# A change to a kernel

A Trainium2 kernel in Tile. Each change is traced through the code before it is run; then its result is given, and at the end why.

## The inputs

From the reference program:

~~~python
D_MODEL = 1024
BATCH = 1
SEQ = 512
DEPTH = 1
HEAD_DIM = 64
MOBA_HEADS = 8
NSA_HEADS = 8
NSA_GROUPS = 2
NSA_HPG = NSA_HEADS // NSA_GROUPS
N_HEADS_TOTAL = MOBA_HEADS + NSA_HEADS
MOBA_WIDTH = MOBA_HEADS * HEAD_DIM
NSA_WIDTH = NSA_HEADS * HEAD_DIM
NSA_KV_WIDTH = NSA_GROUPS * HEAD_DIM
MOBA_BLOCK = 256
MOBA_TOPK = 3
CMP_LEN = 32
CMP_STRIDE = 16
CMP_HIDDEN = 256
SEL_BLOCK = 64
SEL_TOPN = 16
WINDOW = 512
NUM_BUCKETS = 32
MAX_DISTANCE = 1024
Q_CHUNK = 64
EPS = 1e-6
NEG = -1e30
BIG = 1e30
SPLIT_SIZES = (MOBA_WIDTH, MOBA_WIDTH, MOBA_WIDTH, MOBA_WIDTH, NSA_WIDTH, NSA_KV_WIDTH, NSA_KV_WIDTH, NSA_KV_WIDTH, NSA_KV_WIDTH, NSA_KV_WIDTH, NSA_KV_WIDTH, 3 * NSA_HEADS, NSA_WIDTH, 2 * D_MODEL)
IN_WIDTH = sum(SPLIT_SIZES)
kernel_name = 'hybrid_moba_nsa_gated_block'
_drawn_inputs = setup_inputs
def setup_inputs(seed: int = 0) -> dict:
    key = jax.random.key(seed)
    ks = jax.random.split(key, 19)
    def normal(k, shape, s):
        return jax.random.normal(k, shape, jnp.float32) * s
    def gain(k, shape):
        return 1.0 + 0.1 * jax.random.normal(k, shape, jnp.float32)
    L = DEPTH
    flat = CMP_LEN * HEAD_DIM
    return {
        'x': normal(ks[0], (BATCH, SEQ, D_MODEL), 1.0),
        'norm_w': gain(ks[1], (L, D_MODEL)),
        'w_in': normal(ks[2], (L, D_MODEL, IN_WIDTH), D_MODEL ** -0.5),
        'q_norm_a': gain(ks[3], (L, HEAD_DIM)),
        'k_norm_a': gain(ks[4], (L, HEAD_DIM)),
        'q_norm_b': gain(ks[5], (L, HEAD_DIM)),
        'k_norm_cmp': gain(ks[6], (L, HEAD_DIM)),
        'k_norm_sel': gain(ks[7], (L, HEAD_DIM)),
        'k_norm_win': gain(ks[8], (L, HEAD_DIM)),
        'cmp_pos_k': normal(ks[9], (L, CMP_LEN, HEAD_DIM), 0.1),
        'cmp_w1_k': normal(ks[10], (L, flat, CMP_HIDDEN), flat ** -0.5),
        'cmp_w2_k': normal(ks[11], (L, CMP_HIDDEN, HEAD_DIM), CMP_HIDDEN ** -0.5),
        'cmp_pos_v': normal(ks[12], (L, CMP_LEN, HEAD_DIM), 0.1),
        'cmp_w1_v': normal(ks[13], (L, flat, CMP_HIDDEN), flat ** -0.5),
        'cmp_w2_v': normal(ks[14], (L, CMP_HIDDEN, HEAD_DIM), CMP_HIDDEN ** -0.5),
        'rel_bias': normal(ks[15], (NUM_BUCKETS, N_HEADS_TOTAL), 0.5),
        'w_branch_a': normal(ks[16], (L, MOBA_WIDTH, D_MODEL), MOBA_WIDTH ** -0.5),
        'w_branch_b': normal(ks[17], (L, NSA_WIDTH, D_MODEL), NSA_WIDTH ** -0.5),
        'w_out': normal(ks[18], (L, D_MODEL, D_MODEL), D_MODEL ** -0.5),
    }
def setup_inputs(seed=0):
    import zlib
    import numpy as np
    out = dict(_drawn_inputs(seed))
    spreads = {}
    factors = {'norm_w': 3.103,
     'q_norm_a': 8.0,
     'k_norm_a': 8.0,
     'q_norm_b': 8.0,
     'k_norm_cmp': 8.0,
     'k_norm_sel': 8.0,
     'k_norm_win': 8.0,
     'cmp_pos_k': 8.0,
     'cmp_pos_v': 7.002}
    for name, (base, spread) in spreads.items():
        noise = np.random.default_rng([zlib.crc32(name.encode()), seed]).standard_normal(out[name].shape)
        drawn = base * np.exp(spread * noise) if base else spread * noise
        out[name] = jnp.asarray(drawn.astype(out[name].dtype))
    for name, factor in factors.items():
        out[name] = (out[name] * factor).astype(out[name].dtype)
    return out
~~~

## The kernel

This version passes the check below.

~~~python
from contextlib import ExitStack
import numpy as np
import concourse.bass as bass
import concourse.tile as tile
from concourse import mybir
from concourse._compat import with_exitstack
F32 = mybir.dt.float32
F32R = mybir.dt.float32r
AF = mybir.ActivationFunctionType
ALU = mybir.AluOpType
AX = mybir.AxisListType
S = 512
D = 1024
DH = 64
P = 128
NT = S // P
KT = D // P
NEG = -1e30
EPS = 1e-6
TW = 640
C32 = 32
CMPH = 256
COFF, NCST = {}, 0
for _n, _w in (("ident", P), ("ii", DH), ("cmask", NT * C32), ("rowv", NT), ("hmask", 4), ("pos", 32), ("w2", 256)):
    COFF[_n] = (NCST, _w)
    NCST += _w
POFF = [0, 128, 384, 768]
WT = 560
NATT = 26
NST = 11
NRAW = 6
RATIO = 1.1
QA, KA_, VA, ZA, QB, KC, VC, KSL, VSL, KWN, VWN, GB, ZB, GM = (
    0, 512, 1024, 1536, 2048, 2560, 2688, 2816, 2944, 3072, 3200, 3328, 3352, 3864)
def tok_pieces():
    r = lambda a, n: list(range(a, a + n))
    d = {f"qk{p}": r(QA + 128 * p, 128) + r(KA_ + 128 * p, 128) for p in range(4)}
    d.update({f"v{i}": r(VA + 256 * i, 256) for i in range(2)})
    d.update({f"qb{i}": r(QB + 256 * i, 256) for i in range(2)})
    d["kb"] = r(KSL, 128) + r(KWN, 128) + r(GB, 24)
    d["vb"] = r(VSL, 128) + r(VWN, 128)
    return d
def chan_pieces():
    out = {"kc": KC, "vc": VC}
    for j in range(4):
        out[f"za{j}"] = ZA + 128 * j
        out[f"zb{j}"] = ZB + 128 * j
    for j in range(16):
        out[f"gm{j}"] = GM + 128 * j
    return out
def tok_layout():
    lay, n = {}, 0
    for name, cols in tok_pieces().items():
        lay[name] = (n, KT // 2, len(cols))
        n += KT // 2
    return lay, n
@with_exitstack
def hybrid_kernel(ctx: ExitStack, tc: tile.TileContext, x, norm_w, wtok, wchan, gains, w1,
                  relone, wbr, wout, consts, out):
    nc = tc.nc
    cp = ctx.enter_context(tc.tile_pool(name="cp", bufs=1))
    wp = ctx.enter_context(tc.tile_pool(name="wp", bufs=6))
    pg = ctx.enter_context(tc.tile_pool(name="pg", bufs=2, space=bass.MemoryType.PSUM))
    pss = ctx.enter_context(tc.tile_pool(name="pss", bufs=2, space=bass.MemoryType.PSUM))
    pst = ctx.enter_context(tc.tile_pool(name="pst", bufs=2, space=bass.MemoryType.PSUM))
    pso = ctx.enter_context(tc.tile_pool(name="pso", bufs=1, space=bass.MemoryType.PSUM))
    psm = ctx.enter_context(tc.tile_pool(name="psm", bufs=1, space=bass.MemoryType.PSUM))
    drp = ctx.enter_context(tc.tile_pool(name="drp", bufs=1, space=bass.MemoryType.DRAM))
    ctx.enter_context(tc.manual_schedule(engines={mybir.EngineType.PE}))
    uid = [0]
    def nm(s):
        uid[0] += 1
        return f"{s}{uid[0]}"
    hi_engine = [0]
    def load_w(src, n, engines="PAP"):
        raw = wp.tile([P, WT], F32, name=nm("wr"), tag="wraw", bufs=NRAW)
        nc.sync.dma_start(out=raw[:, :n], in_=src)
        hi = wp.tile([P, WT], F32R, name=nm("wh"), tag="whi")
        lo = wp.tile([P, WT], F32R, name=nm("wl"), tag="wlo")
        e = engines[hi_engine[0] % len(engines)]
        hi_engine[0] += 1
        if e == "P":
            nc.gpsimd.tensor_scalar(hi[:, :n], raw[:, :n], 1.0, 1.0, op0=ALU.mult, op1=ALU.mult)
        elif e == "A":
            nc.scalar.copy(hi[:, :n], raw[:, :n])
        else:
            nc.vector.tensor_copy(hi[:, :n], raw[:, :n])
        nc.vector.tensor_sub(lo[:, :n], raw[:, :n], hi[:, :n].bitcast(F32))
        return hi, lo
    def load_ws(srcs, n, w, engines="PAP"):
        r = []
        for src in srcs:
            hi, lo = load_w(src, n, engines)
            r += [(hi[:, k:k + w], lo[:, k:k + w]) for k in range(0, n, w)]
        return r
    def mm3(dst, sts, mvs):
        n = len(sts)
        cost = dst.shape[-1] * 0.4217 * 3
        for k in range(n):
            (sh, sl), (mh, ml) = sts[k], mvs[k]
            nc.tensor.matmul(dst, sh, mh, start=(k == 0), stop=False)
            nc.tensor.matmul(dst, sh, ml, start=False, stop=False)
            nc.tensor.matmul(dst, sl, mh, start=False, stop=(k == n - 1))
            yield cost
    hh = cp.tile([P, KT, S], F32R, name="hh")
    hl = cp.tile([P, KT, S], F32R, name="hl")
    mhalf = cp.tile([P, 8], F32, name="mhalf")
    nc.gpsimd.memset(mhalf, -0.5)
    cst = cp.tile([P, NCST], F32, name="cst")
    gn = cp.tile([P, 6, DH], F32, name="gn")
    rel = cp.tile([32, 16], F32, name="rel")
    identr = cp.tile([P, P], F32R, name="identr")
    def cview(name):
        o, n = COFF[name]
        return cst[:, o:o + n]
    ident = cview("ident")
    ii = cview("ii")
    cmask = cview("cmask").rearrange("p (b c) -> p b c", b=NT)
    rowv = cview("rowv")
    hmask = cview("hmask")
    pos = cview("pos").rearrange("p (k i) -> p k i", k=2)
    w2t = cview("w2").rearrange("p (k a d) -> p k a d", k=2, a=2)
    def rsqrt_mean(dst, ss, n, w, parts=P):
        nc.vector.tensor_scalar(ss, ss, 1.0 / n, EPS, op0=ALU.mult, op1=ALU.add)
        nc.gpsimd.tensor_tensor(dst, ss, mhalf[:parts, :w], op=ALU.pow)
    ap_ = ctx.enter_context(tc.tile_pool(name="att", bufs=NATT))
    sp = ctx.enter_context(tc.tile_pool(name="sp", bufs=2))
    def att(name, dt=F32R):
        return ap_.tile([P, 512], dt, name=nm(name), tag="a")
    xts = [[att("x", F32) for _ in range(2)] for _ in range(NT)]
    def load_x(t):
        for i in range(2):
            nc.sync.dma_start(out=xts[t][i], in_=x[t * P:(t + 1) * P, i * 512:(i + 1) * 512])
    load_x(0)
    nc.sync.dma_start(out=ident, in_=consts[:, :P])
    nw = sp.tile([P, D], F32, name="nw", tag="P")
    nc.sync.dma_start(out=nw, in_=bass.AP(tensor=norm_w.tensor, offset=norm_w.offset, ap=[[0, P], [1, D]]))
    load_x(1)
    nc.vector.tensor_copy(identr, ident)
    def x_norm(t):
        ss = sp.tile([P, 2], F32, name=nm("xss"), tag="xss", bufs=4)
        for i in range(2):
            sq = sp.tile([P, 512], F32, name=nm("xsq"), tag="sb", bufs=3)
            nc.scalar.activation(sq, xts[t][i], AF.Square, accum_out=ss[:, i:i + 1])
        rr = sp.tile([P, 1], F32, name=nm("xr"), tag="xr", bufs=4)
        nc.vector.tensor_add(ss[:, 0:1], ss[:, 0:1], ss[:, 1:2])
        rsqrt_mean(rr, ss[:, 0:1], D, 1)
        for i in range(2):
            nc.vector.scalar_tensor_tensor(xts[t][i], xts[t][i], rr, nw[:, i * 512:(i + 1) * 512],
                                           op0=ALU.mult, op1=ALU.mult)
    def x_turn(t):
        for g in range(2):
            pt = (pst if g else pss).tile([P, 4, P], F32, name=nm("pxt"), tag="t" if g else "s")
            for k in range(4):
                nc.tensor.transpose(pt[:, k, :], xts[t][g][:, k * P:(k + 1) * P], ident)
            hs = hh[:, 4 * g:4 * g + 4, t * P:(t + 1) * P]
            nc.scalar.copy(hs, pt)
            nc.vector.tensor_sub(hl[:, 4 * g:4 * g + 4, t * P:(t + 1) * P], pt, hs.bitcast(F32))
    padz = []
    for i in range(1):
        a = cp.tile([P, 2, 2 * P], F32R, name=f"padz{i}")
        nc.vector.tensor_scalar_mul(a[:, :, 0:P], ident.unsqueeze(1).to_broadcast([P, 2, P]), 0.0)
        padz.append(a)
    kcs = cp.tile([P, 2, 256], F32R, name="kcs")
    for i in range(2):
        nc.vector.tensor_scalar_mul(kcs[:, i, 64:192], ident, 0.0)
        nc.vector.tensor_scalar_mul(kcs[:, i, 192:256], ident[:, :64], 0.0)
    gate = cp.tile([P, 24, NT], F32, name="gate")
    tlay, _ = tok_layout()
    cnames = list(chan_pieces())
    def gemm_tok(name, emit, before=None):
        i0, nt, n = tlay[name]
        ws = load_ws([wtok[i0 + i][:, :2 * n] for i in range(nt)], 2 * n, n)
        for t in range(NT):
            if before:
                before(t)
            ps = pg.tile([P, 512], F32, name=nm("pgt"), tag="g")
            yield from mm3(ps[:, :n], [(hh[:, k, t * P:(t + 1) * P], hl[:, k, t * P:(t + 1) * P])
                                       for k in range(KT)], ws)
            emit(t, ps)
    def gemm_chan(name, emit):
        c = cnames.index(name)
        ws = load_ws([wchan[c, i] for i in range(2)], 512, P)
        ps = pg.tile([P, 512], F32, name=nm("pgc"), tag="g")
        yield from mm3(ps, ws, [(hh[:, k, :], hl[:, k, :]) for k in range(KT)])
        emit(ps)
    def norm_split(dst, ps, g0, g1=None):
        raw = sp.tile([P, 4, DH], F32, name=nm("nraw"), tag="nraw", bufs=4)
        nc.scalar.copy(raw, ps.rearrange("p (h d) -> p h d", h=4))
        xn = sp.tile([P, 4, DH], F32, name=nm("nxn"), tag="nxn", bufs=4)
        nc.scalar.activation(xn, raw, AF.Square)
        ss = sp.tile([P, 4], F32, name=nm("nss"), tag="nss", bufs=4)
        nc.vector.reduce_sum(ss, xn, axis=AX.X)
        r = sp.tile([P, 4], F32, name=nm("nr"), tag="nr", bufs=4)
        rsqrt_mean(r, ss, DH, 4)
        nc.vector.tensor_mul(xn, raw, r.unsqueeze(2).to_broadcast([P, 4, DH]))
        if g1 is None:
            nc.gpsimd.tensor_mul(xn, xn, gn[:, g0, :].unsqueeze(1).to_broadcast([P, 4, DH]))
        else:
            for i, g in enumerate((g0, g1)):
                nc.gpsimd.tensor_mul(xn[:, 2 * i:2 * i + 2, :], xn[:, 2 * i:2 * i + 2, :],
                                     gn[:, g, :].unsqueeze(1).to_broadcast([P, 2, DH]))
        split(dst, xn)
    def split(dst, src):
        nc.scalar.copy(dst[:, :, 0, :], src)
        nc.vector.tensor_sub(dst[:, :, 1, :], src, dst[:, :, 0, :].bitcast(F32))
    def hl4(t):
        return t.rearrange("p (h s d) -> p h s d", s=2, d=DH)
    toks = {}
    def proj_norm(name, g0, g1=None, before=None):
        toks[name] = [None] * NT
        def emit(t, ps):
            toks[name][t] = att(name)
            norm_split(hl4(toks[name][t]), ps[:, :256], g0, g1)
            if name == "kb":
                e = sp.tile([P, 24], F32, name=nm("ge"), tag="ge")
                nc.scalar.activation(e, ps[:, 256:280], AF.Exp, scale=-1.0)
                nc.vector.tensor_scalar_add(e, e, 1.0)
                nc.vector.reciprocal(gate[:, :, t], e)
        yield from gemm_tok(name, emit, before)
        done.add(name)
    def proj_v(name):
        toks[name] = [None] * NT
        def emit(t, ps):
            toks[name][t] = att(name)
            split(hl4(toks[name][t]), ps[:, :256].rearrange("p (h d) -> p h d", d=DH))
        yield from gemm_tok(name, emit)
        done.add(name)
    rtab = drp.tile([16, TW], F32, name="rtab")
    btab = [drp.tile([4, P, S], F32, name=f"btab{i}") for i in range(4)]
    def bias_rows():
        oh = sp.tile([32, S], F32, name="oh", tag="gmt", bufs=3)
        nc.sync.dma_start(out=oh, in_=relone[:, 16:])
        ps = psm.tile([P, 512], F32, name="pR", tag="m")
        nc.tensor.matmul(ps[:16, :], rel, oh, start=True, stop=True)
        rt = sp.tile([16, TW], F32, name="rt", tag="P")
        nc.gpsimd.memset(rt[:, S:], NEG)
        nc.vector.tensor_copy(rt[:, :S], ps[:16, :])
        nc.sync.dma_start(out=rtab, in_=rt)
        yield 870
    def skew_bias(i):
        base = rtab[4 * i:4 * i + 1, :]
        nc.sync.dma_start(out=btab[i], in_=bass.AP(tensor=base.tensor, offset=base.offset + P - 1,
                                                   ap=[[TW, 4], [-1, P], [1, S]]))
    def load_bias(h):
        T = sp.tile([P, S], F32, name=nm("T"), tag="T")
        nc.sync.dma_start(out=T, in_=btab[h // 4][h % 4])
        return T
    def compress_w(kv):
        box = []
        yield from gemm_chan("kc" if kv == 0 else "vc", box.append)
        ps = box[0]
        X = sp.tile([P, 2, 256], F32, name=nm("X"), tag="sb", bufs=3)
        for g in range(2):
            for l in range(2):
                src = ps[g * 64:(g + 1) * 64, :].rearrange("p (j l) -> p l j", l=2)[:, l, :]
                if l == 0:
                    nc.scalar.copy(X[0:64, g, :], src)
                else:
                    nc.vector.tensor_copy(X[64:128, g, :], src)
        XW = sp.tile([P, 16, 2, C32], F32, name=nm("XW"), tag="P")
        nc.gpsimd.memset(XW[:, :, :, 31:32], 0.0)
        for g in range(2):
            v = X[:, g, :].rearrange("p (c i) -> p i c", i=8)
            for i8 in range(2):
                eng = nc.vector if i8 else nc.gpsimd
                eng.tensor_tensor(XW[:, 8 * i8:8 * i8 + 8, g, 0:31], v[:, :, i8:i8 + 31],
                                  pos[:, kv, 8 * i8:8 * i8 + 8].unsqueeze(2).to_broadcast([P, 8, 31]), op=ALU.add)
        st = []
        for q in range(4):
            xs = att("xs")
            split(xs.rearrange("p (i s c) -> p i s c", s=2, c=64),
                  XW[:, 4 * q:4 * q + 4].rearrange("p i g c -> p i (g c)"))
            st += [xs[:, i * P:(i + 1) * P] for i in range(4)]
        return st
    def compress_h(kv, st):
        hps = pg.tile([P, 512], F32, name=nm("hps"), tag="g")
        for q in range(8):
            ws = load_ws([w1[kv, q]], 512, 256)
            for i in range(2):
                c = 2 * q + i
                nc.tensor.matmul(hps[:, :256], st[c], ws[i][0], start=(c == 0), stop=False)
                nc.tensor.matmul(hps[:, :256], st[c], ws[i][1], start=False, stop=(c == 15))
                yield 216
        hs = sp.tile([P, CMPH], F32, name=nm("hs"), tag="c1")
        nc.scalar.copy(hs, hps[:, :256])
        return hs
    def compress_g(hs):
        u = psm.tile([P, 512], F32, name=nm("pu"), tag="m")
        for a in range(2):
            nc.tensor.matmul(u[:, a * 64:(a + 1) * 64], hs[:, a * P:(a + 1) * P], ii, start=True, stop=True)
        u = u[:, :P]
        t1 = sp.tile([P, P], F32, name=nm("gt"), tag="c2")
        nc.scalar.activation(t1, u, AF.Square)
        nc.vector.tensor_scalar(t1, t1, 0.044715, 1.0, op0=ALU.mult, op1=ALU.add)
        nc.vector.tensor_mul(t1, t1, u)
        nc.scalar.activation(t1, t1, AF.Tanh, scale=0.7978845608028654)
        nc.vector.scalar_tensor_tensor(t1, t1, 1.0, u, op0=ALU.add, op1=ALU.mult)
        return t1
    def compress_k2(G):
        ps = psm.tile([P, 512], F32, name="pk2", tag="m")
        for a in range(2):
            nc.tensor.matmul(ps[:64, :64], G[:, a * 64:(a + 1) * 64], w2t[:, 0, a, :], start=(a == 0), stop=(a == 1))
        kr = sp.tile([64, DH], F32, name="kr", tag="c4", bufs=1)
        nc.vector.tensor_scalar_mul(kr, ps[:64, :64], 0.5)
        sq = sp.tile([64, DH], F32, name="ksq", tag="c5", bufs=1)
        ss = sp.tile([64, 1], F32, name="kss", tag="nss", bufs=4)
        nc.scalar.activation(sq, kr, AF.Square, accum_out=ss)
        r = sp.tile([64, 1], F32, name="kr1", tag="nr", bufs=4)
        rsqrt_mean(r, ss, DH, 1, 64)
        nc.vector.scalar_tensor_tensor(kr, kr, r, gn[:64, 3, :], op0=ALU.mult, op1=ALU.mult)
        kh = sp.tile([64, 2, DH], F32R, name="kh", tag="c6", bufs=1)
        nc.scalar.copy(kh[:, 0, :], kr)
        nc.vector.tensor_sub(kh[:, 1, :], kr, kh[:, 0, :].bitcast(F32))
        return kh
    def compress_k3(kh):
        pt = psm.tile([P, 512], F32R, name="pkt", tag="m")
        nc.tensor.transpose(pt[:, :64], kh.rearrange("p s d -> p (s d)"), identr[:64, :64])
        nc.scalar.copy(kcs[:, 0, :64], pt[:, :64].bitcast(F32))
        nc.vector.tensor_copy(kcs[0:64, 1, :64], pt[64:128, :64].bitcast(F32))
        nc.scalar.copy(kcs[64:128, 1, :64], pt[0:64, :64].bitcast(F32))
        done.add("cmpk")
    vz = []
    def compress_v2(t1):
        G = sp.tile([P, 4, 4, C32], F32, name="Gv", tag="sb", bufs=3)
        nc.vector.tensor_copy(G, t1.rearrange("p (q c) -> p q c", c=C32).unsqueeze(2).to_broadcast([P, 4, 4, C32]))
        ps = psm.tile([P, 512], F32, name="pv2", tag="m")
        for g in range(2):
            for a in range(2):
                nc.tensor.matmul(ps[:, g * 64:(g + 1) * 64], G[:, 2 * a + g].rearrange("p r c -> p (r c)"),
                                 w2t[:, 1, a, :], start=(a == 0), stop=(a == 1))
        vr = sp.tile([P, 2, DH], F32, name="vr", tag="c8", bufs=1)
        nc.vector.tensor_scalar_mul(vr, ps[:, :P].rearrange("p (g d) -> p g d", g=2), 0.5)
        vh = sp.tile([P, 2, 2, DH], F32R, name="vh", tag="c9", bufs=1)
        split(vh, vr)
        for g in range(2):
            vz.append(att("vz"))
            for i in range(4):
                nc.vector.tensor_scalar_mul(vz[g][:, i * P:(i + 1) * P],
                                            vh[:, g].rearrange("p s d -> p (s d)").bitcast(F32), hmask[:, i:i + 1])
        done.add("cmpv")
    def stack(srcs, pool, tag):
        pt = pool.tile([P, 512], F32R, name=nm("pq"), tag=tag)
        for t in range(NT):
            nc.tensor.transpose(pt[:, t * P:(t + 1) * P], srcs[t], identr)
        return pt
    def heads(name, i):
        return [toks[name][t][:, i * P:(i + 1) * P] for t in range(NT)]
    def q_stack(srcs):
        pt = stack(srcs, psm, "m")
        qs = sp.tile([P, S], F32R, name=nm("qs"), tag="st", bufs=NST)
        nc.scalar.copy(qs, pt.bitcast(F32))
        return qs
    def k_stack(srcs):
        pt = stack(srcs, pst, "t")
        ks = sp.tile([P, S], F32R, name=nm("ks"), tag="st", bufs=NST)
        kx = sp.tile([P, S], F32R, name=nm("kx"), tag="st", bufs=NST)
        nc.scalar.copy(ks, pt.bitcast(F32))
        nc.vector.tensor_copy(kx[0:64, :], pt[64:128, :].bitcast(F32))
        nc.scalar.copy(kx[64:128, :], pt[0:64, :].bitcast(F32))
        return ks, kx
    npz = [0]
    class Unit:
        def __init__(u, q, ks, v, T, gate, first, last, before=None, after=None):
            u.q, u.ks, u.v, u.T, u.gate = q, ks, v, T, gate
            u.first, u.last, u.before, u.after = first, last, before, after
        def start(u):
            u.pb = sp.tile([P, 1280], F32, name=nm("P"), tag="P")
            u.st = sp.tile([P, 3, NT], F32, name=nm("sst"), tag="sst", bufs=3)
        def qk(u, b):
            qs, (ks, kx), st = u.q(), u.ks(), u.st
            L = P * (b + 1)
            n = max(L, 256)
            sps = pss.tile([P, 512], F32, name=nm("sps"), tag="s")
            nc.tensor.matmul(sps[:, :n], qs[:, b * P:(b + 1) * P], ks[:, :n], start=True, stop=False)
            nc.tensor.matmul(sps[:, :n], qs[:, b * P:(b + 1) * P], kx[:, :n], start=False, stop=True)
            sb = sp.tile([P, S], F32, name=nm("sb"), tag="sb", bufs=3)
            nc.vector.tensor_tensor_reduce(sb[:, :L], sps[:, :L], u.T()[:, S - L:], scale=-1.0, scalar=3e38,
                                           op0=ALU.add, op1=ALU.min, accum_out=st[:, 0, b:b + 1])
            pv = u.pb[:, POFF[b]:POFF[b] + L]
            nc.scalar.activation(pv, sb[:, :L], AF.Exp, bias=st[:, 0, b:b + 1], scale=-1.0,
                                 accum_out=st[:, 1, b:b + 1])
            nc.vector.reciprocal(st[:, 2, b:b + 1], st[:, 1, b:b + 1])
            g = 1.0 if u.gate is None else u.gate[:, b:b + 1]
            nc.gpsimd.tensor_scalar(pv, pv, st[:, 2, b:b + 1], g, op0=ALU.mult, op1=ALU.mult)
            return n * 0.4217 * 2
        def tr(u, kb):
            pt = pst.tile([P, 512], F32, name=nm("pt"), tag="t")
            for b in range(kb, NT):
                nc.tensor.transpose(pt[:, (b - kb) * P:(b - kb + 1) * P],
                                    u.pb[:, POFF[b] + kb * P:POFF[b] + (kb + 1) * P], ident)
            w = S - kb * P
            if kb < 3:
                ph = wh = sp.tile([P, S], F32R, name=nm("ph"), tag="ph", bufs=3)[:, :w]
                pl = wl = sp.tile([P, S], F32R, name=nm("pl"), tag="pl", bufs=3)[:, :w]
            else:
                z = padz[0]
                npz[0] += 1
                ph, pl, wh, wl = z[:, 0, P:], z[:, 1, P:], z[:, 0, :], z[:, 1, :]
            nc.scalar.copy(ph, pt[:, :w])
            nc.vector.tensor_sub(pl, pt[:, :w], ph.bitcast(F32))
            u.p = getattr(u, "p", {})
            u.p[kb] = wh, wl
            return (4 - kb) * 109
        def pv(u, kb):
            if kb == 0:
                if u.first:
                    O[0] = pso.tile([P, 512], F32, name=nm("O"), tag="o")
            wh, wl = u.p[kb]
            n = wh.shape[-1]
            st = u.first and kb == 0
            nc.tensor.matmul(O[0][:, S - n:], u.v()[kb], wh, start=st, stop=False)
            nc.tensor.matmul(O[0][:, S - n:], u.v()[kb], wl, start=False,
                             stop=(u.last and kb == 3 and not u.before))
            c = n * 0.4217 * 2
            if kb == 3 and u.last:
                if u.before:
                    u.before(O[0])
                    c += 432
                u.after(O[0])
            return c
    O = [None]
    done = set()
    ys = {}
    zs = {}
    yhl = {}
    def o_out(O, m, h):
        c = (m, h // 2)
        row = 64 * (h % 2)
        if row == 0:
            ys[c] = att("ys", F32)
        tmp = sp.tile([DH, S], F32, name=nm("ot"), tag="gmt", bufs=3)
        nc.scalar.copy(tmp, O[64:128, :])
        nc.vector.tensor_add(ys[c][row:row + 64, :], O[0:64, :], tmp)
        if row:
            done.add(("y",) + c)
            y_try(c)
    def y_try(c):
        if ("y",) + c in done and c in zs:
            nc.gpsimd.tensor_mul(ys[c], ys[c], zs[c])
    def moba_units():
        us = []
        for h in range(8):
            p, i = h // 2, h % 2
            box = {}
            def pre(h=h, p=p, i=i, box=box):
                yield ("need", f"qk{p}")
                yield ("need", f"v{h // 4}")
                box["q"] = q_stack(heads(f"qk{p}", i))
                yield 224
                box["k"] = k_stack(heads(f"qk{p}", 2 + i))
                box["T"] = load_bias(h)
                yield 224
            u = Unit(lambda box=box: box["q"], lambda box=box: box["k"], lambda h=h: heads(f"v{h // 4}", h % 4),
                     lambda box=box: box["T"], None, True, True, None, lambda o, h=h: o_out(o, "a", h))
            us.append((pre, u))
        return us
    def nsa_units(g):
        us = []
        box = {"q": []}
        def pre0():
            for n in ("kb", "vb", f"qb{g}", "cmpk", "cmpv"):
                yield ("need", n)
            sc = sp.tile([P, 4, NT, C32], F32, name=nm("sc"), tag="sb", bufs=3)
            box["sc"] = sc
            box["k"] = []
            for br in range(2):
                box["k"].append(k_stack(heads("kb", 2 * br + g)))
                yield 224
            for i in range(4):
                q = q_stack(heads(f"qb{g}", i))
                box["q"].append(q)
                yield 224
            for i in range(4):
                q = box["q"][i]
                for b2 in range(2):
                    sps = pss.tile([P, 2, 256], F32, name=nm("scp"), tag="s")
                    for b in range(2):
                        bs = slice((2 * b2 + b) * P, (2 * b2 + b + 1) * P)
                        nc.tensor.matmul(sps[:, b, :], q[:, bs], kcs[:, 0], start=True, stop=False)
                        nc.tensor.matmul(sps[:, b, :], q[:, bs], kcs[:, 1], start=False, stop=True)
                    nc.vector.tensor_add(sc[:, i, 2 * b2:2 * b2 + 2, :], sps[:, :, g * C32:(g + 1) * C32],
                                         cmask[:, 2 * b2:2 * b2 + 2, :])
                    yield 440
            m = sp.tile([P, 16], F32, name=nm("cm"), tag="cm")
            s3 = sc.rearrange("p i b c -> p (i b) c")
            bc = lambda z: z.unsqueeze(2).to_broadcast([P, 16, C32])
            nc.vector.reduce_max(m, s3, axis=AX.X)
            nc.vector.tensor_sub(s3, s3, bc(m))
            nc.scalar.activation(s3, s3, AF.Exp)
            den = sp.tile([P, 16], F32, name=nm("cd"), tag="cd")
            nc.vector.reduce_sum(den, s3, axis=AX.X)
            nc.vector.reciprocal(den, den)
            d4 = den.rearrange("p (i b) -> p i b", b=NT)
            nc.vector.tensor_mul(d4, d4, rowv.unsqueeze(1).to_broadcast([P, 4, NT]))
            gc = gate[:, 12 * g:12 * g + 12, :].rearrange("p (i k) b -> p i k b", k=3)
            nc.vector.tensor_mul(d4, d4, gc[:, :, 0, :])
            pcs = sp.tile([P, NT, 4, C32], F32, name=nm("pc"), tag="gmt", bufs=3)
            nc.gpsimd.tensor_mul(pcs.rearrange("p b i c -> p i b c"), sc, d4.unsqueeze(3).to_broadcast([P, 4, NT, C32]))
            box["pcs"] = pcs
            box["T", 0] = load_bias(8 + 4 * g)
        def pre1():
            pt = pst.tile([P, 512], F32, name=nm("pct"), tag="t")
            for b in range(NT):
                nc.tensor.transpose(pt[:, b * P:(b + 1) * P], box["pcs"][:, b].rearrange("p i c -> p (i c)"), ident)
            ch = att("ch")
            cl = att("cl")
            nc.scalar.copy(ch, pt)
            nc.vector.tensor_sub(cl, pt, ch.bitcast(F32))
            box["c"] = (ch, cl)
            yield 436
        for i in range(4):
            h = 4 * g + i
            for br in range(2):
                def before(o, i=i):
                    nc.tensor.matmul(o, vz[g][:, i * P:(i + 1) * P], box["c"][0], start=False, stop=False)
                    nc.tensor.matmul(o, vz[g][:, i * P:(i + 1) * P], box["c"][1], start=False, stop=True)
                def pre(i=i, h=h, br=br):
                    if i == 0 and br == 0:
                        yield from pre0()
                    elif br == 0:
                        box["T", i] = load_bias(8 + h)
                    if i == 1 and br == 0:
                        yield from pre1()
                u = Unit(lambda i=i: box["q"][i], lambda br=br: box["k"][br], lambda br=br: heads("vb", 2 * br + g),
                         lambda i=i: box["T", i], gate[:, 3 * h + 1 + br, :], br == 0, br == 1,
                         before if br == 1 else None, lambda o, h=h: o_out(o, "b", h))
                us.append((pre, u))
        return us
    def attention():
        units = nsa_units(0) + nsa_units(1) + moba_units()
        pres = [p() for p, _ in units]
        yield from pres[0]
        yield from pres[1]
        prev = None
        for n in range(len(units) + 1):
            u = units[n][1] if n < len(units) else None
            nxt = pres[n + 2] if n + 2 < len(units) else iter(())
            if u:
                u.start()
            for s in range(NT):
                if u:
                    yield u.qk(NT - 1 - s)
                if prev:
                    yield prev.tr(s)
                    if s > 1:
                        yield prev.pv(s - 2)
                v = next(nxt, None)
                if v is not None:
                    yield v
            if prev:
                yield prev.pv(2)
                yield prev.pv(3)
            yield from nxt
            prev = u
    def zgate(m, j):
        box = []
        yield from gemm_chan(f"z{m}{j}", box.append)
        th = sp.tile([P, S], F32, name=nm("th"), tag="gmt", bufs=3)
        nc.scalar.activation(th, box[0], AF.Tanh, scale=0.5)
        zs[m, j] = att("zs", F32)
        nc.vector.scalar_tensor_tensor(zs[m, j], th, 1.0, box[0], op0=ALU.add, op1=ALU.mult)
        y_try((m, j))
    gms = {}
    def gmgate(w, j):
        box = []
        yield from gemm_chan(f"gm{8 * w + j}", box.append)
        gms[w, j] = sp.tile([P, S], F32, name=nm("gm"), tag="gmt", bufs=3)
        nc.scalar.activation(gms[w, j], box[0], AF.Tanh, scale=0.5)
    def mix(g1, g2, ratio):
        t1 = t2 = 0.0
        live = True
        for v in g1:
            yield v
            t1 += v
            while live and t2 * ratio < t1:
                w = next(g2, None)
                if w is None:
                    live = False
                else:
                    yield w
                    t2 += w
        yield from g2
    def gemms():
        x_norm(0)
        x_norm(1)
        def turns(t):
            if t == 0:
                for u in (2, 3):
                    load_x(u)
                    x_norm(u)
                nc.sync.dma_start(out=gn, in_=bass.AP(tensor=gains.tensor, offset=gains.offset,
                                                      ap=[[0, P], [1, 6 * DH]]))
                nc.sync.dma_start(out=cst[:, P:], in_=consts[:, P:])
                nc.sync.dma_start(out=rel, in_=relone[:, :16])
                nc.vector.tensor_scalar_mul(gn[:, 0, :], gn[:, 0, :], 0.125)
                nc.vector.tensor_scalar_mul(gn[:, 2, :], gn[:, 2, :], 0.125)
            for u in ((0, 1), (2,), (3,), ())[t]:
                x_turn(u)
        yield from proj_norm("qb0", 2, before=turns)
        st0 = yield from compress_w(0)
        st1 = yield from compress_w(1)
        yield from bias_rows()
        def cmp():
            hs = yield from compress_h(0, st0)
            hs1 = yield from compress_h(1, st1)
            yield 1000
            G = compress_g(hs)
            yield 1000
            kh = compress_k2(G)
            yield 1500
            compress_k3(kh)
            G = compress_g(hs1)
            yield 1500
            compress_v2(G)
        def kv():
            yield from proj_norm("kb", 4, 5)
            yield from proj_v("vb")
        yield from mix(kv(), cmp(), 1.9)
        skew_bias(2)
        yield "go"
        yield from proj_norm("qb1", 2)
        skew_bias(3)
        for j in range(4):
            yield from zgate("b", j)
        for j in range(2):
            yield from zgate("a", j)
        skew_bias(0)
        yield from proj_norm("qk0", 0, 1)
        yield from proj_v("v0")
        yield from proj_norm("qk1", 0, 1)
        yield from zgate("a", 2)
        skew_bias(1)
        yield from proj_norm("qk2", 0, 1)
        yield from proj_v("v1")
        yield from proj_norm("qk3", 0, 1)
        yield from zgate("a", 3)
        yield "end"
    A, F = attention(), gemms()
    fdone = [False]
    def fstep():
        v = next(F, "end") if not fdone[0] else "end"
        if v == "end":
            fdone[0] = True
        return v
    while fstep() != "go":
        pass
    ta = tf = 0.0
    for v in A:
        if isinstance(v, tuple):
            while v[1] not in done:
                c = fstep()
                assert c != "end", v
                if not isinstance(c, str):
                    tf += c
            ta = max(ta, tf / RATIO)
            continue
        ta += v
        while tf < ta * RATIO and not fdone[0]:
            c = fstep()
            if not isinstance(c, str):
                tf += c
    while not fdone[0]:
        fstep()
    for c in [(m, j) for m in "ab" for j in range(4)]:
        hi, lo = att("yh"), att("yl")
        nc.scalar.copy(hi, ys[c])
        nc.vector.tensor_sub(lo, ys[c], hi.bitcast(F32))
        yhl[c] = hi, lo
    def run(g):
        for _ in g:
            pass
    mh, ml = [], []
    for j in range(8):
        run(gmgate(0, j))
        run(gmgate(1, j))
        gm = [gms[0, j], gms[1, j]]
        ws = load_ws([wbr[j, i] for i in range(2)], 512, P)
        for w in range(2):
            ps = pg.tile([P, 512], F32, name=nm("pbr"), tag="g")
            run(mm3(ps, ws[4 * w:4 * w + 4], [yhl["ab"[w], k] for k in range(4)]))
            nc.vector.scalar_tensor_tensor(gm[w], gm[w], 1.0, ps, op0=ALU.add, op1=ALU.mult)
        nc.gpsimd.tensor_add(gm[0], gm[0], gm[1])
        a = sp.tile([P, S], F32R, name=nm("mh"), tag="st", bufs=NST)
        if j < 3:
            b = sp.tile([P, S], F32R, name=nm("ml"), tag="st", bufs=NST)
        else:
            b = sp.tile([P, S], F32R, name=nm("ml"), tag=("ph", "pl")[j % 2], bufs=3)
        nc.scalar.copy(a, gm[0])
        nc.vector.tensor_sub(b, gm[0], a.bitcast(F32))
        mh.append(a)
        ml.append(b)
    xr = {}
    for half in range(2):
        for t in range(NT):
            xr[t, half] = att("xr", F32)
            nc.sync.dma_start(out=xr[t, half], in_=x[t * P:(t + 1) * P, half * 512:(half + 1) * 512])
    for c in range(4):
        ws = load_ws([wout[c, i] for i in range(4)], 512, 256)
        for t in range(NT):
            ps = pg.tile([P, 512], F32, name=nm("po"), tag="g")
            run(mm3(ps[:, :256], [(mh[k][:, t * P:(t + 1) * P], ml[k][:, t * P:(t + 1) * P]) for k in range(KT)], ws))
            xv = xr[t, c // 2][:, (c % 2) * 256:(c % 2 + 1) * 256]
            nc.vector.scalar_tensor_tensor(xv, ps[:, :256], 0.25, xv, op0=ALU.mult, op1=ALU.add)
            nc.sync.dma_start(out=out[t * P:(t + 1) * P, c * 256:(c + 1) * 256], in_=xv)
def _consts():
    i = np.arange(S)
    edges = np.array([16, 21, 27, 35, 46, 59, 77, 99, 128, 166, 216, 280, 363, 470])
    dist = S - 1 - i
    bucket = np.where(dist < 16, dist, 16 + (dist[:, None] >= edges[None, 1:]).sum(1))
    onehot = (np.arange(32)[:, None] == bucket[None, :]).astype(np.float32)
    ident = np.eye(P, dtype=np.float32)
    ii = np.concatenate([np.eye(64, dtype=np.float32)] * 2, 0)
    t = np.arange(NT)[None, :] * P + np.arange(P)[:, None]
    c = np.arange(C32)
    cmask = np.where(16 * c[None, None, :] + 31 <= t[:, :, None], 0.0, NEG).astype(np.float32)
    rowv = (t >= 31).astype(np.float32)
    hmask = (np.arange(P)[:, None] // C32 == np.arange(4)[None, :]).astype(np.float32)
    return onehot, dict(ident=ident, ii=ii, cmask=cmask.reshape(P, -1), rowv=rowv, hmask=hmask)
def _layout(inp):
    f = {k: np.asarray(v) for k, v in inp.items()}
    w_in = f["w_in"][0]
    lay, n = tok_layout()
    wtok = np.zeros((n, P, WT), np.float32)
    for name, cols in tok_pieces().items():
        i0, nt, m = lay[name]
        wtok[i0:i0 + nt, :, :2 * m] = w_in[:, cols].reshape(nt, 2, P, m).transpose(0, 2, 1, 3).reshape(nt, P, 2 * m)
    ch = lambda w: w.reshape(-1, 4, P, P).transpose(0, 2, 1, 3).reshape(-1, P, 4 * P)
    wchan = np.stack([ch(w_in[:, c:c + P]) for c in chan_pieces().values()])
    gains = np.concatenate([f[k][0] for k in ("q_norm_a", "k_norm_a", "q_norm_b", "k_norm_cmp",
                                               "k_norm_sel", "k_norm_win")])
    posT = np.stack([f[k][0].reshape(16, 2, DH).transpose(1, 2, 0).reshape(P, 16)
                     for k in ("cmp_pos_k", "cmp_pos_v")], 1)
    w1 = np.stack([f[k][0].reshape(8, 2, P, CMPH).transpose(0, 2, 1, 3).reshape(8, P, 512)
                   for k in ("cmp_w1_k", "cmp_w1_v")])
    w2 = np.stack([f[k][0].reshape(2, P, DH).transpose(1, 0, 2) for k in ("cmp_w2_k", "cmp_w2_v")], 1)
    wbr = np.stack([np.concatenate([ch(f[k][0][:, j * P:(j + 1) * P]) for k in ("w_branch_a", "w_branch_b")], 0)
                    for j in range(8)])
    wo = f["w_out"][0].reshape(4, 2, P, 4, 256).transpose(3, 0, 2, 1, 4).reshape(4, 4, P, 512)
    onehot, cd = _consts()
    cd.update(pos=posT.reshape(P, -1), w2=w2.reshape(P, -1))
    d = dict(x=f["x"][0], norm_w=f["norm_w"][0], wtok=wtok, wchan=wchan, gains=gains, w1=w1,
             relone=np.concatenate([f["rel_bias"], onehot], 1), wbr=wbr, wout=wo,
             consts=np.concatenate([cd[k] for k in COFF], 1))
    return {k: np.ascontiguousarray(v) for k, v in d.items()}
_ORDER = ["x", "norm_w", "wtok", "wchan", "gains", "w1", "relone", "wbr", "wout", "consts"]
def kernel(**inputs):
    import concourse.bacc as bacc
    from concourse.bass_utils import run_bass_kernel_spmd
    lay = _layout(inputs)
    nc = bacc.Bacc("TRN2", target_bir_lowering=False, num_devices=1)
    arrays, args = {}, []
    for name in _ORDER:
        a = lay[name]
        arrays[f"in_{name}"] = a
        args.append(nc.dram_tensor(f"in_{name}", a.shape, mybir.dt.from_np(a.dtype), kind="ExternalInput").ap())
    args.append(nc.dram_tensor("out_y", (S, D), F32, kind="ExternalOutput").ap())
    with tile.TileContext(nc, schedule_with_timeline_sim=True) as tc:
        hybrid_kernel(tc, *args)
    r = run_bass_kernel_spmd(nc, [arrays], core_ids=[0])
    return r.results[0]["out_y"].reshape(1, S, D)
~~~

## The check

Each version is built for the chip and then run in the instruction-level simulator with its race detector on. The run must end, and the outputs must be finite and agree with the reference within bounds. A version can fail by a data race, a semaphore race, a deadlock, NaN or inf, wrong values, a read of memory that it has not written, or a refusal by the build. The simulator fills memory that was never written with NaN and refuses most reads of bytes that still belong to an earlier tile. Tile gives a tile its slot at its first write; tiles of one tag take their slots in the order in which the code first writes them, while other ready work may be reordered; a deadlock over slots is found when the kernel is built.

## Change 1, to the kernel above

~~~diff
--- before.py
+++ after.py
@@ -26,10 +26,11 @@
     NCST += _w
 POFF = [0, 128, 384, 768]
 WT = 560
-NATT = 26
-NST = 11
+NATT = 37
 NRAW = 6
-RATIO = 1.1
+RATIO_A = 2.4
+RATIO_B = 1.0
+MIX = 3.5
 QA, KA_, VA, ZA, QB, KC, VC, KSL, VSL, KWN, VWN, GB, ZB, GM = (
     0, 512, 1024, 1536, 2048, 2560, 2688, 2816, 2944, 3072, 3200, 3328, 3352, 3864)
 def tok_pieces():
@@ -258,20 +259,20 @@
                     nc.scalar.copy(X[0:64, g, :], src)
                 else:
                     nc.vector.tensor_copy(X[64:128, g, :], src)
-        XW = sp.tile([P, 16, 2, C32], F32, name=nm("XW"), tag="P")
-        nc.gpsimd.memset(XW[:, :, :, 31:32], 0.0)
-        for g in range(2):
-            v = X[:, g, :].rearrange("p (c i) -> p i c", i=8)
-            for i8 in range(2):
-                eng = nc.vector if i8 else nc.gpsimd
-                eng.tensor_tensor(XW[:, 8 * i8:8 * i8 + 8, g, 0:31], v[:, :, i8:i8 + 31],
-                                  pos[:, kv, 8 * i8:8 * i8 + 8].unsqueeze(2).to_broadcast([P, 8, 31]), op=ALU.add)
         st = []
-        for q in range(4):
-            xs = att("xs")
-            split(xs.rearrange("p (i s c) -> p i s c", s=2, c=64),
-                  XW[:, 4 * q:4 * q + 4].rearrange("p i g c -> p i (g c)"))
-            st += [xs[:, i * P:(i + 1) * P] for i in range(4)]
+        for i8 in range(2):
+            XW = att("XW", F32).rearrange("p (i g c) -> p i g c", g=2, c=C32)
+            nc.gpsimd.memset(XW[:, :, :, 31:32], 0.0)
+            for g in range(2):
+                v = X[:, g, :].rearrange("p (c i) -> p i c", i=8)
+                (nc.vector if g else nc.gpsimd).tensor_tensor(
+                    XW[:, :, g, 0:31], v[:, :, i8:i8 + 31],
+                    pos[:, kv, 8 * i8:8 * i8 + 8].unsqueeze(2).to_broadcast([P, 8, 31]), op=ALU.add)
+            for q in range(2):
+                xs = att("xs")
+                split(xs.rearrange("p (i s c) -> p i s c", s=2, c=64),
+                      XW[:, 4 * q:4 * q + 4].rearrange("p i g c -> p i (g c)"))
+                st += [xs[:, i * P:(i + 1) * P] for i in range(4)]
         return st
     def compress_h(kv, st):
         hps = pg.tile([P, 512], F32, name=nm("hps"), tag="g")
@@ -348,13 +349,13 @@
         return [toks[name][t][:, i * P:(i + 1) * P] for t in range(NT)]
     def q_stack(srcs):
         pt = stack(srcs, psm, "m")
-        qs = sp.tile([P, S], F32R, name=nm("qs"), tag="st", bufs=NST)
+        qs = att("qs")
         nc.scalar.copy(qs, pt.bitcast(F32))
         return qs
     def k_stack(srcs):
         pt = stack(srcs, pst, "t")
-        ks = sp.tile([P, S], F32R, name=nm("ks"), tag="st", bufs=NST)
-        kx = sp.tile([P, S], F32R, name=nm("kx"), tag="st", bufs=NST)
+        ks = att("ks")
+        kx = att("kx")
         nc.scalar.copy(ks, pt.bitcast(F32))
         nc.vector.tensor_copy(kx[0:64, :], pt[64:128, :].bitcast(F32))
         nc.scalar.copy(kx[64:128, :], pt[0:64, :].bitcast(F32))
@@ -528,7 +529,7 @@
                 us.append((pre, u))
         return us
     def attention():
-        units = nsa_units(0) + nsa_units(1) + moba_units()
+        units = moba_units() + nsa_units(0) + nsa_units(1)
         pres = [p() for p, _ in units]
         yield from pres[0]
         yield from pres[1]
@@ -597,10 +598,15 @@
                 nc.vector.tensor_scalar_mul(gn[:, 2, :], gn[:, 2, :], 0.125)
             for u in ((0, 1), (2,), (3,), ())[t]:
                 x_turn(u)
-        yield from proj_norm("qb0", 2, before=turns)
+        yield from proj_norm("qk0", 0, 1, before=turns)
+        yield from bias_rows()
+        skew_bias(0)
+        yield from proj_v("v0")
+        yield "go"
+        yield from proj_norm("qk1", 0, 1)
+        skew_bias(1)
         st0 = yield from compress_w(0)
         st1 = yield from compress_w(1)
-        yield from bias_rows()
         def cmp():
             hs = yield from compress_h(0, st0)
             hs1 = yield from compress_h(1, st1)
@@ -613,28 +619,23 @@
             G = compress_g(hs1)
             yield 1500
             compress_v2(G)
-        def kv():
+        def rest():
+            yield from proj_norm("qk2", 0, 1)
+            yield from proj_v("v1")
+            yield from proj_norm("qk3", 0, 1)
+            skew_bias(2)
+            yield from proj_norm("qb0", 2)
             yield from proj_norm("kb", 4, 5)
             yield from proj_v("vb")
-        yield from mix(kv(), cmp(), 1.9)
-        skew_bias(2)
-        yield "go"
+        yield from mix(rest(), cmp(), MIX)
+        skew_bias(3)
+        for j in range(2):
+            yield from zgate("a", j)
         yield from proj_norm("qb1", 2)
-        skew_bias(3)
+        for j in range(2, 4):
+            yield from zgate("a", j)
         for j in range(4):
             yield from zgate("b", j)
-        for j in range(2):
-            yield from zgate("a", j)
-        skew_bias(0)
-        yield from proj_norm("qk0", 0, 1)
-        yield from proj_v("v0")
-        yield from proj_norm("qk1", 0, 1)
-        yield from zgate("a", 2)
-        skew_bias(1)
-        yield from proj_norm("qk2", 0, 1)
-        yield from proj_v("v1")
-        yield from proj_norm("qk3", 0, 1)
-        yield from zgate("a", 3)
         yield "end"
     A, F = attention(), gemms()
     fdone = [False]
@@ -646,17 +647,20 @@
     while fstep() != "go":
         pass
     ta = tf = 0.0
+    ratio = RATIO_A
     for v in A:
         if isinstance(v, tuple):
+            if v[1] == "kb":
+                ratio = RATIO_B
             while v[1] not in done:
                 c = fstep()
                 assert c != "end", v
                 if not isinstance(c, str):
                     tf += c
-            ta = max(ta, tf / RATIO)
+            ta = tf = 0.0
             continue
         ta += v
-        while tf < ta * RATIO and not fdone[0]:
+        while tf < ta * ratio and not fdone[0]:
             c = fstep()
             if not isinstance(c, str):
                 tf += c
@@ -681,11 +685,8 @@
             run(mm3(ps, ws[4 * w:4 * w + 4], [yhl["ab"[w], k] for k in range(4)]))
             nc.vector.scalar_tensor_tensor(gm[w], gm[w], 1.0, ps, op0=ALU.add, op1=ALU.mult)
         nc.gpsimd.tensor_add(gm[0], gm[0], gm[1])
-        a = sp.tile([P, S], F32R, name=nm("mh"), tag="st", bufs=NST)
-        if j < 3:
-            b = sp.tile([P, S], F32R, name=nm("ml"), tag="st", bufs=NST)
-        else:
-            b = sp.tile([P, S], F32R, name=nm("ml"), tag=("ph", "pl")[j % 2], bufs=3)
+        a = att("mh")
+        b = att("ml")
         nc.scalar.copy(a, gm[0])
         nc.vector.tensor_sub(b, gm[0], a.bitcast(F32))
         mh.append(a)
~~~

### Trace

1. The hunks in order.
 - Constants: `NATT` 26→37, `NST` gone, `RATIO` split into `RATIO_A`/`RATIO_B`, `MIX = 3.5`.
 - `compress_w`: `XW` leaves tag "P" and becomes two [P,512] tiles of tag "a", interleaved with the `xs` tiles.
 - `q_stack`/`k_stack`: `qs`, `ks`, `kx` move from "st" to "a".
 - `attention`: MoBA units come first, then NSA g0 and g1.
 - `gemms`: order is now qk0, `bias_rows`, `skew_bias(0)`, v0, "go", qk1, `skew_bias(1)`, the two `compress_w`, then a mix of six projections with `cmp`, then gates and qb1.
 - Driver: the ratio changes at need "kb"; `ta` and `tf` are reset at each need.
 - Tail: `mh`/`ml` move to "a".

2. Space. Tag "st" held 11 × 512 × 4 = 22528 B per partition; tag "a" grows by 11 × 2048 = 22528 B. Tag "P" keeps its size, since `u.pb` is 1280 × 4 = 5120 B and the old `XW` was 4096 B. The "ph"/"pl" width is unchanged. The SBUF total is equal. No name `NST` or `RATIO` remains in the printed uses.

3. `compress_w` indices. The new view is `"p (i g c) -> p i g c"`, g=2, c=32, so i=8. For i8=0, `v[:, :, 0:31]` meets `pos[:, kv, 0:8]`; for i8=1, `v[:, :, 1:32]` meets `pos[:, kv, 8:16]`. The old code had the same pairs. `XW[:, 4*q:4*q+4]` with q in {0,1} gives global i = 8·i8+4q.., so `st` keeps its order of 16 chunks. Column 31 is memset per tile and 0:31 is written for both g, so every word read by `split` is written. In the changed lines the GpSimd and VectorE operands are all SBUF.

4. Producers before consumers. Does qk0 at t=0 read `gn` before it is loaded? `before(0)` loads and scales `gn`, and loads `cst[:, P:]` and `rel`; `emit(0)` follows. `bias_rows` reads `rel` later still. `skew_bias(0)` reads `rtab` after `nc.sync.dma_start(out=rtab, in_=rt)`. The Trainium skill says two DMAs on one queue are not ordered, so a semaphore is needed. `rtab` is a pool tile and the read AP names the same tensor, over offsets 0..638 of each row, so Tile has a RAW edge to generate. Heads 4–7 read `btab[1]` after need qk2, past `skew_bias(1)`. Heads 8–11 read `btab[2]` after need kb, past `skew_bias(2)`, and `load_bias(12)` follows need qb1, past `skew_bias(3)`.

5. Do the needs end? qk1, qk2, v1 and qk3 lie after "go" in F; kb, vb, qb0, cmpk and cmpv are inside the mix; qb1 lies before "end". So `assert c != "end"` holds.

6. Tag "T", 2 slots. A MoBA `pre` has four yields, so `load_bias(n+2)` runs at s=3, after `u.qk(0)` of unit n: T(n) is dead and two remain. NSA unit 8's `load_bias` ends `pre0`, after unit 6's qk. Unit 10's runs at n=8, s=0, when T(7) is dead and T(8) live. It fits.

7. Tag "P", 2 slots: `nw`, `rt`, then only the `pb` tiles. Had `XW` stayed, it would sit among two live `pb` tiles; it no longer does. Unit n−2's `pb` is dead after `tr(3)` in iteration n−1.

8. Tag "a", 37 slots, is the serious question: can an allocation find 37 tiles whose last readers come later in PE program order? Costs: a 256-wide projection is about 10364, a channel one 5182, `cmp` 11912, a unit about 3900.
 - Start: 8 x tiles, freed by `x_turn`; then qk0 4 + v0 4 = 8. `pres[0]` and `pres[1]` add 6, giving 14, and free qk0.
 - n=0: need qk1 adds 4, giving 14. Unit 2's three replace unit 0's.
 - n=1: both `compress_w` run about here: 8 xs, two XW transient. Live at the end: v0 4, units 2 and 3 6, xs 8, ys 1 = 19.
 - n=2: qk2 +4 gives 23. Need v1 forces four more, so at most 27; `compress_h(0)` frees four xs on the way.
 - n=3 to n=5: v0/v1, qk2 (during n=3), qk3, two units, ys and partial qb0/kb/vz give roughly 20 to 24.

9. The middle peak, n=6, with `pre0` of g0. All of kb and vb are forced. After unit 6's qk: v1 4, unit 7 3, ys 3, kb 4, vb 4, vz 2, qb0 4 = 24. Two `k_stack` add 4, four `q_stack` add 4: 32. F may be in `zgate("a", 0)` meanwhile, but ys a0 is complete, so `y_try` consumes zs at once: 33. That is below 37. After the fourth stack qb0 dies, leaving 28.

10. Second NSA group, n=14: kb 4, vb 4, vz 2, ys 6, k of br1 2 (br0's pair dies with unit 14's qk), q 1, ch/cl 2, qb1 4 = 25. The new k tiles make 29, then kb dies, and the q tiles bring 29 again. A pending zs or two gives about 31. Later additions (ys b2/b3, zs, ch/cl) replace kb and qb1.

11. Tail: splitting ys gives 16 yh/yl tiles. `mh`/`ml` add 16 while yh/yl live to j=7: 32. The eight `xr` come after those readers in program order: 16 + 8. No cycle: program order itself is a schedule that fits, and first writes follow it.

12. Other pools under the new interleaving. pg has 2 slots: `hps` holds one, the projection the other, and each `ps` is emitted before the next. Weights have 6 slots: four for a projection plus one for `compress_h`. psm "m" is filled and evacuated inside one generator step. "gmt": `pcs` lives from n=6 to n=8 with short `th`/`ot`, within 3. "sb": `sc` plus one `sb` or `Gv`, within 3. pso: unit 7 ends with `pv(3)` at n=8, and unit 8 opens `O` at n=9.

13. PSUM rules. Accumulation flags are untouched; groups sharing an `O` bank open with `start=st` on the full 512 width at kb=0, so the Trainium skill's rule that the first matmul clears the bank's bits still holds for both unit kinds. `before` still stops the NSA group.

14. Weighing. No arithmetic changes; the riskiest new access is the allocation of `qs`/`ks`/`kx` from the shared tag during `pre0` at n=6, about 33 of 37, closed by `NATT = 37`. The residual doubt is the hand-made AP over `rtab`, now read soon after its write, and the approximate slot counts. The forecast is a pass.

Verdict before the run: it passes the check (chance of passing: 88 in 100).

### Result

The version passed the check.

## Why change 1 passed

A near version deadlocked:

~~~text
DeadlockException: Deadlock detected!
Tile T225_1100 (needed by I-1101, InstDMACopy from kernel.py::248) is waiting for a slot of tag 'T' of pool 'sp' (bufs=2); all of that tag's slots are held by T113_640, T159_866.
Tile XW168_898 (needed by I-899, InstMemset from kernel.py::263) is waiting for a slot of tag 'P' of pool 'sp' (bufs=2); all of that tag's slots are held by P114_648, P160_871.
Tile wh239_1155 (needed by I-1157, InstTensorCopy from kernel.py::86) is waiting for a slot of tag 'whi' of pool 'wp' (bufs=6); all of that tag's slots are held by wh198_1012, wh201_1018, wh204_1024, wh207_1030, wh214_1048, wh220_1084.
[cut]
~~~

From that version to this one:

~~~diff
--- before.py
+++ after.py
@@ -260,18 +260,18 @@
                 else:
                     nc.vector.tensor_copy(X[64:128, g, :], src)
-        XW = sp.tile([P, 16, 2, C32], F32, name=nm("XW"), tag="P")
-        nc.gpsimd.memset(XW[:, :, :, 31:32], 0.0)
-        for g in range(2):
-            v = X[:, g, :].rearrange("p (c i) -> p i c", i=8)
-            for i8 in range(2):
-                eng = nc.vector if i8 else nc.gpsimd
-                eng.tensor_tensor(XW[:, 8 * i8:8 * i8 + 8, g, 0:31], v[:, :, i8:i8 + 31],
-                                  pos[:, kv, 8 * i8:8 * i8 + 8].unsqueeze(2).to_broadcast([P, 8, 31]), op=ALU.add)
         st = []
-        for q in range(4):
-            xs = att("xs")
-            split(xs.rearrange("p (i s c) -> p i s c", s=2, c=64),
-                  XW[:, 4 * q:4 * q + 4].rearrange("p i g c -> p i (g c)"))
-            st += [xs[:, i * P:(i + 1) * P] for i in range(4)]
+        for i8 in range(2):
+            XW = att("XW", F32).rearrange("p (i g c) -> p i g c", g=2, c=C32)
+            nc.gpsimd.memset(XW[:, :, :, 31:32], 0.0)
+            for g in range(2):
+                v = X[:, g, :].rearrange("p (c i) -> p i c", i=8)
+                (nc.vector if g else nc.gpsimd).tensor_tensor(
+                    XW[:, :, g, 0:31], v[:, :, i8:i8 + 31],
+                    pos[:, kv, 8 * i8:8 * i8 + 8].unsqueeze(2).to_broadcast([P, 8, 31]), op=ALU.add)
+            for q in range(2):
+                xs = att("xs")
+                split(xs.rearrange("p (i s c) -> p i s c", s=2, c=64),
+                      XW[:, 4 * q:4 * q + 4].rearrange("p i g c -> p i (g c)"))
+                st += [xs[:, i * P:(i + 1) * P] for i in range(4)]
         return st
     def compress_h(kv, st):
~~~

The easiest place to break is tag "P" of pool `sp`, which has two slots. While unit n runs, both hold `u.pb` tiles: the current unit's and that of `prev`. The new order calls `compress_w` from `fstep()` after "go", between attention steps, where the starting kernel ran it before any unit existed.

The near version kept `XW = sp.tile([P, 16, 2, C32], F32, name=nm("XW"), tag="P")`, and its message says XW168_898 waits while P114_648 and P160_871 hold both slots. By the name counters these are likely units 0 and 1. P114 is free only after unit 0's last `prev.tr(s)`. The tensor engine is under `manual_schedule`, and `compress_h` matmuls, which need `st` and so `XW`, are likely queued ahead of that transpose: counting names back from T225 (`pq`, `ks`, `kx` are 222 to 224), wh214, likely the first `w1` load, comes before 216 to 218, the `sps`, `sb` and `pt` of the last `qk` and `tr`, while wh220 comes after them. T225_1100 and wh239_1155 then likely wait behind the stalled tensor queue.

`XW = att("XW", F32)` takes the tile out of "P", leaving only `pb` tiles there during attention. `NATT = 37` leaves room in tag "a". Both versions share the rest, so the deciding rule, a slot freed only after its last reader, comes from the message and the code.

On a chip. No chip run of this version is shown, and a pass in the simulator leaves that open.

The trace in hindsight. The forecast was right. Step 7 decided it: `XW` "would sit among two live `pb` tiles; it no longer does". It stopped short of the cycle through `compress_h` on the tensor queue, and step 14 put the main risk in tag "a" instead.

Recounted: 11 × 2048 = 22528 bytes; 6912 + 5000 = 11912 for `cmp`; 24 + 8 + 1 = 33 tiles at n=6, and 25 at n=14.

The pass settles two open doubts for the checker: the `rtab` access pattern raised no race, and the approximate slot counts hid no deadlock. Step 4's semaphore rests on Tile's dependency tracking, which the printed code does not show.

To carry over. When work that used to finish before a pipelined loop is moved inside it, check each pool tag it shares with the loop: if the loop's live tiles fill the tag, and the freeing instruction is queued behind a consumer of the moved tile, the build deadlocks.
